# A change to a kernel

A Trainium2 kernel in Tile. Each change is traced through the code before it is run; then its result is given, and at the end why.

## The inputs

From the reference program:

~~~python
D_MODEL = 4096
BATCH = 1
SEQ = 256
DEPTH = 2
N_EVEN = (DEPTH + 1) // 2
N_ODD = DEPTH // 2
EPS = 1e-6
ROPE_THETA = 500000.0
HEAD_DIM = 128
ROT_DIM = HEAD_DIM // 4
S5_WIDTH = D_MODEL // 4
S5_GROUP = 16
S5_GROUPS = S5_WIDTH // S5_GROUP
S5_STATE = 64
DIL_PATTERNS = ((128, 1), (512, 4), (2048, 16))
N_DIL = len(DIL_PATTERNS)
DIL_HEADS = D_MODEL // 512
DIL_WIDTH = DIL_HEADS * HEAD_DIM
EVEN_IN = 2 * S5_WIDTH + 3 * N_DIL * DIL_WIDTH + DIL_WIDTH
EVEN_MIX = S5_WIDTH + DIL_WIDTH
MLA_HEADS = D_MODEL // HEAD_DIM
MLA_NOPE = HEAD_DIM - ROT_DIM
MLA_V = HEAD_DIM
Q_RANK = 1536
KV_RANK = 512
IDX_HEADS = D_MODEL // 128
IDX_DIM = 128
IDX_TOPK_MAX = 256
Q_BLOCK = 128
C_WIDTH = MLA_HEADS * MLA_V
ODD_IN = Q_RANK + KV_RANK + ROT_DIM + IDX_DIM + IDX_HEADS + C_WIDTH
kernel_name = 'hybrid_s5_dilated_dsa_trunk'
~~~

The reference program's inputs, by name, type and shape:

~~~text
x: float32 [1, 256, 4096]
even_norm: float32 [1, 4096]
even_w_in: float32 [1, 4096, 12288]
s5_lambda_re: float32 [1, 64, 64]
s5_lambda_im: float32 [1, 64, 64]
s5_log_step: float32 [1, 64]
s5_b_re: float32 [1, 64, 64, 16]
s5_b_im: float32 [1, 64, 64, 16]
s5_c_re: float32 [1, 64, 16, 64]
s5_c_im: float32 [1, 64, 16, 64]
s5_d: float32 [1, 1024]
s5_glu_w: float32 [1, 1024, 1024]
s5_glu_b: float32 [1, 1024]
even_w_out: float32 [1, 2048, 4096]
odd_norm: float32 [1, 4096]
odd_w_in: float32 [1, 4096, 6336]
mla_q_norm: float32 [1, 1536]
mla_kv_norm: float32 [1, 512]
idx_k_norm: float32 [1, 128]
mla_w_uq: float32 [1, 1536, 4096]
mla_w_uk: float32 [1, 512, 32, 96]
mla_w_uv: float32 [1, 512, 32, 128]
idx_w_q: float32 [1, 1536, 4096]
odd_w_out: float32 [1, 4096, 4096]
final_norm: float32 [4096]
~~~

## The kernel

This version passes the check below. Parts that the changes do not touch are left out, as marked.

~~~python
import math
import numpy as np
import concourse.bass as bass
import concourse.tile as tile
from concourse import mybir
F32 = mybir.dt.float32
F32R = mybir.dt.float32r
I32 = mybir.dt.int32
AF = mybir.ActivationFunctionType
OP = mybir.AluOpType
D = 4096
L = 256
EPS = 1e-6
# ... lines 14 to 47 left out
def _blocks(n):
    k = -(-n // 512)
    out, o = [], 0
    for i in range(k):
        w = min(-(-n // (k * 16)) * 16, n - o)
        out.append((o, w))
        o += w
    return out
def head_cols(h):
    c = []
    for g in range(3):
        for j in range(2):
            b = 2 * S5W + g * 3 * 1024 + j * 1024 + h * HD
            c.append(np.arange(b, b + HD))
    for g in range(3):
        b = 2 * S5W + g * 3 * 1024 + 2 * 1024 + h * HD
        c.append(np.arange(b, b + HD))
    b = 2 * S5W + 9 * 1024 + h * HD
    c.append(np.arange(b, b + HD))
    return np.concatenate(c)
def column_plan():
    plan = {}
    plan['even_in'] = ([np.arange(0, 1024)] + [head_cols(h) for h in range(NH_E)]
                       + [np.arange(1024, 2048)])
    cq = np.arange(0, QR)
    rest = np.arange(QR, QR + KVR + ROT + HD + NH)
    gate = np.arange(QR + KVR + ROT + HD + NH, 6336)
# ... lines 75 to 81 stand in the diff
    for g in range(8):
        c = []
        for h in range(4 * g, 4 * g + 4):
            c += [np.arange(h * HD + ROT, (h + 1) * HD), np.arange(h * HD, h * HD + ROT)]
        uq.append(np.concatenate(c))
    plan['uq'] = uq
    plan['uk'] = [np.arange(g * 384, (g + 1) * 384) for g in range(8)]
    plan['uv'] = [np.arange(g * 512, (g + 1) * 512) for g in range(8)]
    return plan
PER_STEP = {'uq': 2, 'uk': 2, 'uv': 2}
EVEN_OUT_K = list(range(8, 15)) + list(range(0, 8)) + [15]
def pack_weight(w, chunks, kper, korder=None):
    kt = w.shape[0] // 128
    korder = korder or list(range(kt))
    w3 = w.reshape(kt, 128, w.shape[1])
    out = []
    for cols in chunks:
        for s in range(0, kt, kper):
            blk = w3[korder[s:s + kper]][:, :, cols]
            out.append(blk.transpose(1, 0, 2).reshape(-1))
    return np.concatenate(out)
def lay_out(inp):
    f = {k: np.asarray(v) for k, v in inp.items()}
    a = {}
    x = f['x'][0]
    a['xtok'] = np.ascontiguousarray(x)
    a['xT'] = np.ascontiguousarray(x.T.reshape(8, 4, 128, L).transpose(0, 2, 1, 3).reshape(8, 128, 4 * L))
    plan = column_plan()
    a['w_even_in'] = pack_weight(f['even_w_in'][0], plan['even_in'], 1)
    a['w_glu'] = pack_weight(f['s5_glu_w'][0], plan['glu'], 1)
    a['w_even_out'] = pack_weight(f['even_w_out'][0], plan['even_out'], 1, EVEN_OUT_K)
    a['w_odd_in'] = pack_weight(f['odd_w_in'][0], plan['odd_in'], 1)
    a['w_iq'] = pack_weight(f['idx_w_q'][0], plan['iq'], 1)
# ... lines 115 to 121 stand in the diff
    put('ge', f['even_norm'][0].reshape(32, 128).T)
    put('go', f['odd_norm'][0].reshape(32, 128).T)
    put('gq', f['mla_q_norm'][0].reshape(12, 128).T)
    put('gkv', f['mla_kv_norm'][0].reshape(4, 128).T)
    def pairs(v):
        return v.reshape(NPAIR, 128).T
    put('lre', pairs(f['s5_lambda_re'][0]))
    put('lim', pairs(f['s5_lambda_im'][0]))
    put('lst', pairs(np.repeat(f['s5_log_step'][0][:, None], 64, 1)))
    put('sd', f['s5_d'][0].reshape(8, 128).T)
    put('nv', np.concatenate([np.arange(16), 16 * np.arange(16)]).astype(np.float32)[None])
    inv = (500000.0 ** (-np.arange(0, ROT, 2) / ROT)).astype(np.float32)
    ang = np.arange(L, dtype=np.float32)[:, None] * inv[None]
    c, s = np.cos(ang.astype(np.float64)).astype(np.float32), np.sin(ang.astype(np.float64)).astype(np.float32)
    rope = np.concatenate([c, c, -s, s], 1).reshape(2, 128, 64).transpose(1, 0, 2).reshape(128, 128)
    put('rope', rope)
    a['sp'] = sp
    i = np.arange(128)[:, None]
    j = np.arange(128)[None, :]
    mk = np.zeros((128, 3, 256), np.float32)
    for g, dil in enumerate((1, 4, 16)):
        same = (i - j) % dil == 0
        if g == 0:
            off = (i + 128 - j) <= 128
        else:
            off = same
        mk[:, g, :128] = np.where(off & same, 0.0, NEG)
        mk[:, g, 128:] = np.where((j <= i) & same, 0.0, NEG)
    a['mk'] = mk.reshape(128, 768)
    a['ident'] = np.eye(128, dtype=np.float32)
    def blockdiag(re, im):
        o = np.zeros((128, NPAIR, 2, 32), np.float32)
        for r, v in enumerate((re, im)):
# ... lines 155 to 158 left out
    a['bpad'] = np.ascontiguousarray(
# ... lines 160 to 163 left out
    a['gfin'] = f['final_norm'].reshape(1, D)
    return {k: np.ascontiguousarray(v) for k, v in a.items()}
SHAPES = {
    'xtok': (L, D), 'xT': (8, 128, 1024), 'w_even_in': (D * 12288,), 'w_glu': (1024 * 1024,),
    'w_even_out': (2048 * D,), 'w_odd_in': (D * 6336,), 'w_iq': (QR * D,), 'w_uq': (QR * D,),
    'w_uk': (KVR * 3072,), 'w_uv': (KVR * D,), 'w_odd_out': (D * D,), 'sp': (128, SPW),
    'mk': (128, 768), 'ident': (128, 128), 'bpad': (8, 128, 256), 'cpad': (128, 2048),
    'glub': (1, 1024), 'gkidx': (1, HD), 'gfin': (1, D),
}
class Chunk:
    def __init__(self, name, w, off, ks, kper, ncols, act, evac, req=None, begin=None):
# ... lines 175 to 180 stand in the diff
    def add(self, gen, rate=1.0, first=False):
        j = [gen, rate, 0.0, False]
        self.jobs.insert(0, j) if first else self.jobs.append(j)
        return j
    def step(self, j):
        if j[3]:
            return
        try:
# ... lines 189 to 192 left out
    def advance(self):
        for j in list(self.jobs):
# ... lines 195 to 198 left out
    def finish(self, j):
        while not j[3]:
            self.step(j)
def build(nc, t, debug=None, marks=None):
    with tile.TileContext(nc) as tc:
        _build(nc, tc, t, debug, marks)
def _build(nc, tc, t, debug, marks):
    from contextlib import ExitStack
    ctx = ExitStack()
    with ctx:
        cp = ctx.enter_context(tc.tile_pool(name="const", bufs=1))
        big = ctx.enter_context(tc.tile_pool(name="big", bufs=1))
        st = ctx.enter_context(tc.tile_pool(name="stream", bufs=1))
        ps = ctx.enter_context(tc.tile_pool(name="psum", bufs=1, space=bass.MemoryType.PSUM))
        dr = ctx.enter_context(tc.tile_pool(name="dram", bufs=1, space=bass.MemoryType.DRAM))
        ctx.enter_context(tc.manual_schedule())
        V, A, G, T, DMA = nc.vector, nc.scalar, nc.gpsimd, nc.tensor, nc.sync
        banks = [ps.tile([128, 512], F32, name=f"bank{i}") for i in range(8)]
        x2d = dr.tile([L, D], F32, name="x2d") if debug is None or 'x2' not in debug else debug['x2']
        gated = dr.tile([128, 2, D], F32, name="gated") if debug is None or 'gate' not in debug else debug['gate']
        main_set = list(range(6))
        side_set = [6, 7]
        rot = {'main': 0, 'side': 0}
        def side_bank():
            b = banks[side_set[rot['side'] % len(side_set)]]
# ... lines 224 to 227 left out
        mhalf = cp.tile([128, 2], F32, name="mhalf")
        rstd = cp.tile([128, 2], F32, name="rstd")
        ss = cp.tile([128, 2, 8], F32, name="ss")
        tmp2 = cp.tile([128, 4, 2], F32, name="tmp2")
# ... lines 232 to 235 left out
        steps = []
        side = Side()
        def add_chunk(c):
            n = len(c.ks) // c.kper
            for i in range(n):
                steps.append((c, i, i == 0, i == n - 1))
        raw, hl = {}, {}
        def dma(i):
            c, s, _, _ = steps[i]
            wd = c.kper * c.ncols
            r = st.tile([128, wd], F32, name="wr", tag="wr", bufs=3)
            o = c.off + s * 128 * wd
            DMA.dma_start(r, t[c.w][o:o + 128 * wd].rearrange("(p c) -> p c", p=128))
            raw[i] = r
        def split(i):
# ... lines 251 to 258 stand in the diff
        def matmul(i):
            c, s, first, last = steps[i]
            if first:
                nb = len(c.blocks)
# ... lines 263 to 287 stand in the diff
                V.tensor_tensor(lo, src, hi.bitcast(F32), op=OP.subtract)
            else:
                A.activation(hi, src, AF.Copy, scale=scale)
                V.scalar_tensor_tensor(lo, src, scale, hi.bitcast(F32), op0=OP.mult, op1=OP.subtract)
        def rsqrt(y, v):
            G.tensor_tensor(y, v, mhalf, op=OP.pow)
            a = tmp2[:, 3, :]
            G.tensor_tensor(a, y, y, op=OP.mult)
            G.tensor_tensor(a, a, v, op=OP.mult)
            G.tensor_scalar(a, a, -0.5, 1.5, op0=OP.mult, op1=OP.add)
            G.tensor_tensor(y, y, a, op=OP.mult)
        def total(v, sums):
            m = sums.shape[2]
            if m == 1:
                G.tensor_copy(v, sums[:, :, 0])
            else:
                G.tensor_tensor(v, sums[:, :, 0], sums[:, :, 1], op=OP.add)
                for k in range(2, m):
                    G.tensor_tensor(v, v, sums[:, :, k], op=OP.add)
        def rstd_of(y, sums, n):
            v = tmp2[:, 0, :]
            total(v, sums)
            G.tensor_scalar(v, v, 1.0 / n, EPS, op0=OP.mult, op1=OP.add)
            rsqrt(y, v)
        def factor_of(f, sums, n):
            v, r2 = tmp2[:, 1, :], tmp2[:, 2, :]
            total(v, sums)
            G.tensor_scalar(v, v, 1.0 / n, None, op0=OP.mult)
            G.tensor_tensor(r2, rstd, rstd, op=OP.mult)
            G.tensor_tensor(v, v, r2, op=OP.mult)
            G.tensor_scalar(v, v, EPS, None, op0=OP.add)
            rsqrt(f, v)
            G.tensor_tensor(f, f, rstd, op=OP.mult)
        def evac_scaled(c, dst, scale):
            k = 0
            for q in range(2):
                for b, (o, n) in enumerate(c.blocks):
                    src = c.banks[q][b][:, :n]
                    d = dst(q)[:, o:o + n]
                    if k % 2 == 0:
                        if scale is None:
                            A.activation(d, src, AF.Copy)
                        else:
                            A.activation(d, src, AF.Copy, scale=scale[:, q:q + 1])
                    else:
                        if scale is None:
                            V.tensor_copy(d, src)
                        else:
                            V.tensor_scalar(d, src, scale[:, q:q + 1], None, op0=OP.mult)
                    k += 1
        def rope_to(eng, v, m1, m2, tab_c, tab_s):
            eng.tensor_tensor(m1, v, tab_c, op=OP.mult)
            eng.tensor_tensor(m2[..., 0:16], v[..., 16:32], tab_s[..., 0:16], op=OP.mult)
            eng.tensor_tensor(m2[..., 16:32], v[..., 0:16], tab_s[..., 16:32], op=OP.mult)
            eng.tensor_tensor(v, m1, m2, op=OP.add)
        def rope_tabs(n):
            c = rope[:, :, None, 0:32].to_broadcast([128, 2, n, 32])
            s = rope[:, :, None, 32:64].to_broadcast([128, 2, n, 32])
            return c, s
        ep = ctx.enter_context(ExitStack())
        e = ep.enter_context(tc.tile_pool(name="even", bufs=1))
        xh = big.tile([128, 32, L], F32R, name="xh", tag="xh")
        xl = big.tile([128, 32, L], F32R, name="xl", tag="xl")
# ... lines 351 to 357 left out
        def x_dma(i, k0=0, k1=4):
            if k0 == 0:
                xpiece[i] = e.tile([128, 1024], F32, name="xp", tag="SP", bufs=2)
            DMA.dma_start(xpiece[i][:, k0 * L:k1 * L], t['xT'][i][:, k0 * L:k1 * L])
        def x_split(i, k0=0, k1=4):
            p = xpiece[i]
            for k in range(k0, k1):
                kt = 4 * i + k
# ... lines 366 to 372 stand in the diff
                DMA.dma_start(g, xt[:, :, i * 1024:(i + 1) * 1024])
                yield
                yield
                for q in range(2):
                    A.activation(g[:, q], g[:, q], AF.Square, accum_out=ss[:, q, i:i + 1])
                    yield
            rstd_of(rstd, ss[:, :, 0:4], D)
            yield
        s5 = {}
# ... lines 382 to 400 left out
        def bp_dma(b4):
            bp = e.tile([128, 4, 2, 32], F32, name="bp")
            DMA.dma_start(bp, t['bpad'][b4].rearrange("p (a r c) -> p a r c", a=4, r=2))
            bps[b4] = bp
        def s5_tables(b4):
# ... lines 406 to 409 left out
            kk, z = w['m2'][:, 0], w['m2'][:, 1]
# ... lines 411 to 461 left out
            tm = w['n2'][:, 0]
            crb = cr[:, :, None].to_broadcast([128, 4, 32])
            cib = ci[:, :, None].to_broadcast([128, 4, 32])
            G.tensor_tensor(bb[:, 0], bp[:, :, 0], crb, op=OP.mult)
            G.tensor_tensor(tm, bp[:, :, 1], cib, op=OP.mult)
            G.tensor_tensor(bb[:, 0], bb[:, 0], tm, op=OP.subtract)
            G.tensor_tensor(bb[:, 1], bp[:, :, 1], crb, op=OP.mult)
            G.tensor_tensor(tm, bp[:, :, 0], cib, op=OP.mult)
            G.tensor_tensor(bb[:, 1], bb[:, 1], tm, op=OP.add)
# ... lines 471 to 473 left out
            for r in range(2):
                T.transpose(bk[:, r * 128:(r + 1) * 128], bb[:, r].rearrange("p a c -> p (a c)"), ident)
            for j in range(4):
                rows = slice(32 * j, 32 * j + 32)
                A.activation(bt2[rows, b4 % 2, j], bk[rows, 0:256].rearrange("p (r s) -> p r s", r=2), AF.Copy)
            yield
        def s5_angle_table(p):
            ab = s5['ab', p // 4]
            q = p % 4
            tab = e.tile([128, 2, 16, 16], F32, name="tab", bufs=2)
            n2 = e.tile([128, 2, 16, 16], F32, name="n2", tag="n2")
            a2 = ab[:, :, q, 16:32]
            bc = ab[:, 0, q, 0:16]
            bs = ab[:, 1, q, 0:16]
            G.tensor_tensor(tab, a2[:, :, :, None].to_broadcast([128, 2, 16, 16]),
                            bc[:, None, None, :].to_broadcast([128, 2, 16, 16]), op=OP.mult)
            for r in range(2):
                G.tensor_tensor(n2[:, r], a2[:, 1 - r, :, None].to_broadcast([128, 16, 16]),
                                bs[:, None, :].to_broadcast([128, 16, 16]), op=OP.mult)
            G.tensor_tensor(tab[:, 0], tab[:, 0], n2[:, 0], op=OP.subtract)
# ... lines 494 to 499 stand in the diff
            DMA.dma_start(cpad, t['cpad'].rearrange("p (a r c) -> p a r c", a=NPAIR, r=2))
            dt, lr, mag = tiny("s5dt"), tiny("s5lr"), tiny("s5mag")
            ta, tb, a, b = tiny("s5ta"), tiny("s5tb"), tiny("s5a"), tiny("s5b")
            ki = e.tile([128, NPAIR], I32, name="s5ki")
            s5.update(lr=lr, mag=mag, ta=ta, tb=tb)
            pexp(dt, spc('lst'), a, b, ki)
            yield
            V.tensor_scalar(lr, spc('lre'), -1e-4, None, op0=OP.min)
            V.tensor_tensor(ta, lr, dt, op=OP.mult)
            pexp(mag, ta, a, b, ki)
            yield
            V.tensor_tensor(ta, spc('lim'), dt, op=OP.mult)
            V.tensor_scalar(b, ta, 1.0 / TWO_PI, RND, op0=OP.mult, op1=OP.add)
            V.tensor_scalar(b, b, -RND, None, op0=OP.add)
            V.scalar_tensor_tensor(ta, b, -C1, ta, op0=OP.mult, op1=OP.add)
            V.scalar_tensor_tensor(ta, b, -C2, ta, op0=OP.mult, op1=OP.add)
            V.tensor_scalar(a, ta, RND10, None, op0=OP.add)
            V.tensor_scalar(a, a, -RND10, None, op0=OP.add)
            V.tensor_tensor(tb, ta, a, op=OP.subtract)
            V.scalar_tensor_tensor(tb, b, -C3, tb, op0=OP.mult, op1=OP.add)
            V.tensor_copy(ta, a)
            V.tensor_scalar(cpad[:, :, 1], cpad[:, :, 1], -1.0, None, op0=OP.mult)
            yield
            for _ in s5_tables(0):
                yield
        def s5_main(stage):
            for i in range(4):
                bk = side_bank()
                for k in range(2):
                    ct = 2 * i + k
                    for q in range(2):
                        T.transpose(bk[:, k * L + q * 128:k * L + (q + 1) * 128],
                                    stage[:, q, ct * 128:(ct + 1) * 128], ident)
                A.activation(yT[:, 2 * i:2 * i + 2, :], bk.rearrange("p (k c) -> p k c", k=2), AF.Copy)
# ... lines 534 to 536 left out
            for b4 in range(8):
# ... lines 538 to 541 left out
                for j in range(4):
# ... lines 543 to 560 left out
                    mg = s5['mag'][:, p:p + 1].to_broadcast([128, L])
                    for r in range(2):
                        V.tensor_tensor_scan(sc[:, r], mg, m1[:, r], 0.0, op0=OP.mult, op1=OP.add)
                    sf = e.tile([128, 2, L], F32, name="sf", bufs=4)
# ... lines 565 to 569 left out
                    sfs.append(sf)
# ... lines 571 to 573 left out
                for r in range(2):
                    for j in range(4):
                        rows = slice(32 * j, 32 * j + 32)
                        T.matmul(bk[rows, :L], cpad[:, 4 * b4 + j, r, :], sfs[j][:, r, :], start=(r == 0), stop=(r == 1))
# ... lines 578 to 582 left out
                A.activation(g1, y, AF.Square)
                V.tensor_scalar(g1, g1, 0.044715, 1.0, op0=OP.mult, op1=OP.add)
                V.tensor_tensor(g1, g1, y, op=OP.mult)
                A.activation(g2, g1, AF.Tanh, scale=math.sqrt(2.0 / math.pi))
                V.scalar_tensor_tensor(y, g2, 1.0, y, op0=OP.add, op1=OP.mult)
                yield
            cur['yh'] = big.tile([128, 8, L], F32R, name="yh", tag="mha")
            cur['yl'] = big.tile([128, 8, L], F32R, name="yl", tag="mla")
            for k in range(0, 8, 2):
# ... lines 592 to 605 stand in the diff
            yield
            S = e.tile([128, 3, 384], F32, name="S", tag="SP", bufs=2)
            qk = {}
            def tr(g):
                bk = side_bank()
                for a in range(2):
                    for q in range(2):
                        T.transpose(bk[:, a * L + q * 128:a * L + (q + 1) * 128],
                                    stage[:, q, (2 * g + a) * 128:(2 * g + a + 1) * 128], ident)
                o = e.tile([128, 2, L], F32, name="qkT", bufs=2)
                A.activation(o, bk.rearrange("p (a c) -> p a c", a=2), AF.Copy)
                qk[g] = o
            def score(g):
                bk = side_bank()
                o = qk.pop(g)
                T.matmul(bk[:, 0:128], o[:, 0, 0:128], o[:, 1, 0:128], start=True, stop=True)
                T.matmul(bk[:, 128:384], o[:, 0, 128:256], o[:, 1, :], start=True, stop=True)
# ... lines 623 to 634 left out
            V.tensor_reduce(sm[:, 0], mx, op=OP.max, axis=mybir.AxisListType.X)
            V.tensor_scalar(sm[:, 0], sm[:, 0], -SCALE, None, op0=OP.mult)
            A.activation(S[:, :, 0:128], S[:, :, 0:128], AF.Exp, bias=sm[:, 0, 0:1], scale=SCALE,
                         accum_out=sm[:, 1, 0:1])
            A.activation(S[:, :, 128:384], S[:, :, 128:384], AF.Exp, bias=sm[:, 0, 1:2], scale=SCALE,
                         accum_out=sm[:, 1, 1:2])
# ... lines 641 to 652 left out
            for g in range(3):
                T.matmul(bk[:, 0:128], PT[:, g, 0:128], stage[:, 0, 768 + g * 128:896 + g * 128],
                         start=(g == 0), stop=(g == 2))
            for g in range(3):
                for a in range(2):
                    T.matmul(bk[:, 128:256], PT[:, g, 128 + a * 128:256 + a * 128],
# ... lines 659 to 666 left out
            for q in range(2):
                T.transpose(bk[:, q * 128:(q + 1) * 128], ob[:, q], ident)
            split_to(mhb[:, h, :], mlb[:, h, :], bk[:, :L])
            yield
        cur = {}
        def act_x(k):
            return xh[:, k, :], xl[:, k, :]
        woff = 0
        def req_u(k):
            while cur['xdone'] < k // 4:
                side.step(cur['x'])
        def x_gen():
            cur['xdone'] = 0
            for i in range(1, 8):
                if i + 1 < 8:
                    x_dma(i + 1)
                x_split(i, 0, 2)
                yield
                x_split(i, 2, 4)
                cur['xdone'] = i
# ... lines 687 to 694 stand in the diff
            side.finish(s5['prep'])
            stage = e.tile([128, 2, 1024], F32, name="ustage", tag="A")
            evac_scaled(c, lambda q: stage[:, q], rstd)
            s5['job'] = side.add(s5_main(stage), 0.55)
        add_chunk(Chunk('u', 'w_even_in', 0, list(range(32)), 1, 1024, act_x, evac_u, req=req_u, begin=begin_u))
        woff = D * 1024
        def evac_head(h):
            def f(c):
                if h > 0:
                    side.finish(cur['head'])
                stage = e.tile([128, 2, 1280], F32, name="hstage", tag="A")
                evac_scaled(c, lambda q: stage[:, q], rstd)
                cur['head'] = side.add(even_head(h, stage), 0.65, first=True)
            return f
        for h in range(NH_E):
            add_chunk(Chunk(f'h{h}', 'w_even_in', woff, list(range(32)), 1, 1280, act_x, evac_head(h)))
            woff += D * 1280
        def evac_z(c):
            side.finish(cur['head'])
            side.finish(s5['job'])
            z = e.tile([128, 2, 1024], F32, name="z", tag="A")
            evac_scaled(c, lambda q: z[:, q], rstd)
            cur['z'] = z
            def silu():
                for q in range(2):
                    for b in range(2):
                        zz = z[:, q, b * 512:(b + 1) * 512]
                        th = e.tile([128, 512], F32, name="zt", tag="tab", bufs=2)
                        A.activation(th, zz, AF.Tanh, scale=0.5)
                        V.scalar_tensor_tensor(zz, th, 1.0, zz, op0=OP.add, op1=OP.mult)
                        yield
            cur['zj'] = side.add(silu(), 1.0)
        add_chunk(Chunk('z', 'w_even_in', woff, list(range(32)), 1, 1024, act_x, evac_z))
        def begin_glu():
            gb = e.tile([128, 1024], F32, name="gb", tag="SP", bufs=2)
            DMA.dma_start(gb, t['glub'].to_broadcast([128, 1024]))
            cur['gb'] = gb
        def evac_glu(c):
            side.finish(cur['zj'])
            z, gb = cur['z'], cur['gb']
            for q in range(2):
                for b in range(2):
                    src = c.banks[q][b]
                    th = e.tile([128, 512], F32, name="gt", tag="tab", bufs=2)
                    V.tensor_tensor(th, src, gb[:, b * 512:(b + 1) * 512], op=OP.add)
                    A.activation(th, th, AF.Tanh, scale=0.5)
                    zz = z[:, q, b * 512:(b + 1) * 512]
                    V.scalar_tensor_tensor(zz, th, 1.0, zz, op0=OP.add, op1=OP.mult)
            mha = big.tile([128, 8, L], F32R, name="mha", tag="mha")
            mla = big.tile([128, 8, L], F32R, name="mla", tag="mla")
# ... lines 745 to 750 stand in the diff
                    bk = side_bank()
                    for k in range(2):
                        ct = 2 * i + k
                        for q in range(2):
                            T.transpose(bk[:, k * L + q * 128:k * L + (q + 1) * 128],
                                        z[:, q, ct * 128:(ct + 1) * 128], ident)
                    tm = e.tile([128, 2, L], F32, name="am", tag="m1")
                    V.scalar_tensor_tensor(tm, bk.rearrange("p (k c) -> p k c", k=2), 0.125,
                                           yT[:, 2 * i:2 * i + 2, :], op0=OP.mult, op1=OP.mult)
                    split_to(mha[:, 2 * i:2 * i + 2, :], mla[:, 2 * i:2 * i + 2, :], tm)
                    cur['adone'] = 2 * i + 2
                    yield
            cur['aj'] = side.add(aout(), 1.0)
        add_chunk(Chunk('glu', 'w_glu', 0, list(range(8)), 1, 1024,
                        lambda k: (cur['yh'][:, k, :], cur['yl'][:, k, :]), evac_glu, begin=begin_glu))
        x2h, x2l = {}, {}
        def act_mix(k):
            if k < 8:
                return cur['mha'][:, k, :], cur['mla'][:, k, :]
            return mhb[:, k - 8, :], mlb[:, k - 8, :]
        def req_mix(k):
            if k < 8:
                while cur['adone'] <= k or (k == 7 and not cur['aj'][3]):
                    side.step(cur['aj'])
        xres = {}
        def req_eo(i):
            def f(k):
                req_mix(k)
                if k == (7 if i == 0 else 9):
                    r = e.tile([128, 2, 1024], F32, name="x2s", tag="AB"[i % 2])
                    DMA.dma_start(r, t['xtok'].rearrange("(t p) c -> p t c", p=128)[:, :, i * 1024:(i + 1) * 1024])
                    xres[i] = r
            return f
        def evac_eo(i):
            def f(c):
                if i >= 2:
                    side.finish(cur['x2j', i - 2])
                if i == 0:
                    cur['x2h'] = big.tile([128, 32, L], F32R, name="x2h", tag="xh")
                    cur['x2l'] = big.tile([128, 32, L], F32R, name="x2l", tag="xl")
# ... lines 791 to 797 left out
                def g():
                    for q in range(2):
                        sq = e.tile([128, 1024], F32, name="sq", tag="SP", bufs=2)
                        A.activation(sq, r[:, q], AF.Square, accum_out=ss[:, q, i:i + 1])
                    yield
                    for u in range(4):
                        bk = side_bank()
                        for k in range(2):
                            ct = 2 * u + k
                            for q in range(2):
                                T.transpose(bk[:, k * L + q * 128:k * L + (q + 1) * 128],
                                            r[:, q, ct * 128:(ct + 1) * 128], ident)
                        for k in range(2):
                            kt = 8 * i + 2 * u + k
                            split_to(cur['x2h'][:, kt, :], cur['x2l'][:, kt, :], bk[:, k * L:(k + 1) * L], spc('go', kt))
                        cur['x2done'] = 8 * i + 2 * u + 2
                        yield
                    if i == 3:
                        rstd_of(rstd, ss[:, :, 0:4], D)
                        yield
                cur['x2j', i] = side.add(g(), 0.5)
            return f
        for i in range(4):
            add_chunk(Chunk(f'eo{i}', 'w_even_out', i * 2048 * 1024, EVEN_OUT_K, 1, 1024, act_mix, evac_eo(i),
                            req=req_eo(i)))
# ... lines 823 to 832 left out
            o = od['stack'].enter_context(tc.tile_pool(name="odd", bufs=1))
# ... lines 834 to 869 left out
            def g():
                for q in range(2):
                    sq = o.tile([128, 1152], F32, name="sq")
                    A.activation(sq, stage[:, q], AF.Square, accum_out=ss[:, q, 0:1])
                yield
                yield from cq_split(stage, 0, 9, 0, norm_col)
            od['j1'] = side.add(g(), 0.5)
        def evac_a2(c):
# ... lines 878 to 885 left out
            def g():
                for q in range(2):
                    sq = o.tile([128, 1152], F32, name="sq")
                    A.activation(sq[:, 0:384], stage[:, q, 0:384], AF.Square, accum_out=ss[:, q, 1:2])
                    A.activation(sq[:, 0:512], stage[:, q, c_kv:c_kr], AF.Square, accum_out=ss[:, q, 2:3])
                    A.activation(sq[:, 0:128], stage[:, q, c_ki:c_wi], AF.Square, accum_out=ss[:, q, 3:4])
                factor_of(fq, ss[:, :, 0:2], QR)
                factor_of(fkv, ss[:, :, 2:3], KVR)
                factor_of(fki, ss[:, :, 3:4], HD)
                yield
                yield from cq_split(stage, 0, 3, 9, norm_col)
                kn = o.tile([128, 2, HD], F32, name="kn")
                for q in range(2):
                    V.tensor_scalar(stage[:, q, c_kv:c_kr], stage[:, q, c_kv:c_kr], fkv[:, q:q + 1], None, op0=OP.mult)
                    V.tensor_scalar(krope[:, q], stage[:, q, c_kr:c_ki], rstd[:, q:q + 1], None, op0=OP.mult)
                    V.scalar_tensor_tensor(kn[:, q], stage[:, q, c_ki:c_wi], fki[:, q:q + 1], od['gki'],
                                           op0=OP.mult, op1=OP.mult)
                    V.tensor_scalar(wi[:, q], stage[:, q, c_wi:c_wi + 32], rstd[:, q:q + 1],
                                    (NH ** -0.5) * (HD ** -0.5), op0=OP.mult, op1=OP.mult)
                r1 = o.tile([128, 2, 32], F32, name="r1")
                r2 = o.tile([128, 2, 32], F32, name="r2")
                rope_to(G, krope, r1, r2, rope[:, :, 0:32], rope[:, :, 32:64])
                rope_to(G, kn[:, :, 0:32], r1, r2, rope[:, :, 0:32], rope[:, :, 32:64])
                yield
                yield from cq_split(stage, c_kv, 4, 12, norm_col)
                bk = side_bank()
                for q in range(2):
                    T.transpose(bk[:, q * 128:(q + 1) * 128], kn[:, q], ident)
                A.activation(kiT, bk[:, :L], AF.Copy)
                yield
            od['j2'] = side.add(g(), 0.5)
        off = 0
        add_chunk(Chunk('a1', 'w_odd_in', 0, list(range(32)), 1, 1152, act_x2, evac_a1, req=req_x2))
        off = D * 1152
# ... lines 920 to 930 left out
                def g():
                    yield
                    for q in range(2):
                        for b in range(2):
                            v = xg[:, q, b * 512:(b + 1) * 512]
                            th = o.tile([128, 512], F32, name="th", bufs=2)
                            A.activation(th, v, AF.Tanh, scale=0.5)
                            V.scalar_tensor_tensor(v, th, 1.0, v, op0=OP.add, op1=OP.mult)
                            yield
                        G.dma_start(gated[:, q, i * 1024:(i + 1) * 1024], xg[:, q])
# ... lines 941 to 966 left out
                        V.tensor_scalar(od['acc'][:, s0:s1], rl[:, s0:s1], w, None, op0=OP.mult)
                    else:
                        V.scalar_tensor_tensor(od['acc'][:, s0:s1], rl[:, s0:s1], w, od['acc'][:, s0:s1],
                                               op0=OP.mult, op1=OP.add)
# ... lines 971 to 982 left out
        def begin_iq(i):
            def f():
                if i == 0:
                    side.finish(od['j2'])
                    od['acc'] = od['p'].tile([128, 384], F32, name="iacc")
# ... lines 988 to 990 left out
        def evac_iq(i):
            def f(c):
# ... lines 993 to 997 left out
                r1 = o.tile([128, 2, 8, 32], F32, name="ir1")
                r2 = o.tile([128, 2, 8, 32], F32, name="ir2")
# ... lines 1000 to 1007 left out
        def topk():
# ... lines 1009 to 1011 left out
            acc, cm = od['acc'], od['mk']
# ... lines 1013 to 1076 left out
        def evac_uv(g):
            def f(c):
# ... lines 1079 to 1083 left out
                gt = u['p'].tile([128, 2, 512], F32, name="gt", bufs=3)
# ... lines 1085 to 1087 left out
        def evac_uq(g):
            def f(c):
# ... lines 1090 to 1092 left out
                r1 = p.tile([128, 2, 4, 32], F32, name="ur1")
                r2 = p.tile([128, 2, 4, 32], F32, name="ur2")
# ... lines 1095 to 1100 left out
        def mla_all():
            p = u['p']
            st_ = {}
            def s_tr(h):
                q4, ks = u['q', h // 4], u['k'][h // 4 % 2]
# ... lines 1106 to 1138 left out
            def s_pv(h):
# ... lines 1140 to 1142 left out
                v, gt = u['v', h // 4], u['g', h // 4]
                hs = slice((h % 4) * 128, (h % 4 + 1) * 128)
                T.matmul(bk[:, 0:128], PT[:, 0:128], v[:, 0, hs], start=True, stop=True)
                T.matmul(bk[:, 128:256], PT[:, 128:256], v[:, 0, hs], start=True, stop=False)
                T.matmul(bk[:, 128:256], PT[:, 256:384], v[:, 1, hs], start=False, stop=True)
                ob = p.tile([128, 2, 128], F32, name="uob", bufs=2)
                for q in range(2):
                    V.scalar_tensor_tensor(ob[:, q], bk[:, q * 128:(q + 1) * 128], sm[:, 3, q:q + 1], gt[:, q, hs],
# ... lines 1151 to 1153 left out
            def s_ot(h):
                ob = st_.pop(('ob', h))
                bk = side_bank()
                for q in range(2):
                    T.transpose(bk[:, q * 128:(q + 1) * 128], ob[:, q], ident)
# ... lines 1159 to 1168 left out
                    h = k - i
                    if 0 <= h < NH:
                        stages[i](h)
                        yield
        for g in range(8):
            add_chunk(Chunk(f'uk{g}', 'w_uk', g * KVR * 384, list(range(4)), 2, 384, act_kv, evac_uk(g), begin=begin_uk(g)))
            add_chunk(Chunk(f'uv{g}', 'w_uv', g * KVR * 512, list(range(4)), 2, 512, act_kv, evac_uv(g)))
            add_chunk(Chunk(f'uq{g}', 'w_uq', g * QR * 512, list(range(12)), 2, 512, act_cq, evac_uq(g)))
# ... lines 1177 to 1201 stand in the diff
                if i == 1:
# ... lines 1203 to 1243 stand in the diff
        x_dma(0, 1, 4)
        dma(1)
        x_dma(1)
        dma(2)
        DMA.dma_start(ident, t['ident'])
        G.memset(mhalf, -0.5)
        x_split(0, 0, 1)
        split(0)
        x_split(0, 1, 4)
        split(1)
        n = len(steps)
        for i in range(n):
            c, s, first, last = steps[i]
# ... lines 1257 to 1260 left out
            if first and c.begin:
                c.begin()
            if not first:
                side.advance()
            if c.req:
                for kk in range(c.kper):
                    c.req(c.ks[s * c.kper + kk])
            matmul(i)
            if last:
                c.evac(c)
        if 'stack' in u:
            u['stack'].close()
# ... lines 1273 to 1285 left out
~~~

## The check

Each version is built for the chip and then run in the instruction-level simulator with its race detector on. The run must end, and the outputs must be finite and agree with the reference within bounds. A version can fail by a data race, a semaphore race, a deadlock, NaN or inf, wrong values, a read of memory that it has not written, or a refusal by the build. The simulator fills memory that was never written with NaN and refuses most reads of bytes that still belong to an earlier tile. Tile gives a tile its slot at its first write; tiles of one tag take their slots in the order in which the code first writes them, while other ready work may be reordered; a deadlock over slots is found when the kernel is built.

## Change 1, to the kernel above

~~~diff
--- before.py
+++ after.py
@@ -75,7 +75,7 @@
     plan['odd_in'] = ([cq[:1152], np.concatenate([cq[1152:], rest])]
                       + [gate[i * 1024:(i + 1) * 1024] for i in range(4)])
     plan['even_out'] = [np.arange(i * 1024, (i + 1) * 1024) for i in range(4)]
-    plan['odd_out'] = plan['even_out']
+    plan['odd_out'] = plan['even_out'][:3] + [np.arange(3072, 3584), np.arange(3584, 4096)]
     plan['iq'] = plan['even_out']
     plan['glu'] = [np.arange(1024)]
     uq = []
@@ -115,7 +115,8 @@
     a['w_uq'] = pack_weight(f['mla_w_uq'][0], plan['uq'], 2)
     a['w_uk'] = pack_weight(f['mla_w_uk'][0].reshape(KVR, -1), plan['uk'], 2)
     a['w_uv'] = pack_weight(f['mla_w_uv'][0].reshape(KVR, -1), plan['uv'], 2)
-    a['w_odd_out'] = pack_weight(f['odd_w_out'][0], plan['odd_out'], 1)
+    a['w_odd_out'] = np.concatenate([pack_weight(f['odd_w_out'][0], plan['odd_out'][:3], 1),
+                                     pack_weight(f['odd_w_out'][0], plan['odd_out'][3:], 2)])
     sp = np.zeros((128, SPW), np.float32)
     def put(n, v):
         sp[:, SP[n][0]:SP[n][1]] = v
@@ -175,6 +176,7 @@
         self.name, self.w, self.off, self.ks, self.kper, self.ncols = name, w, off, ks, kper, ncols
         self.act, self.evac, self.req, self.begin = act, evac, req, begin
         self.blocks = _blocks(ncols)
+        self.defer, self.mid = 0, None
 class Side:
     def __init__(self):
         self.jobs = []
@@ -251,8 +253,12 @@
             c = steps[i][0]
             wd = c.kper * c.ncols
             r = raw.pop(i)
-            h = st.tile([128, wd], F32R, name="wh", tag="wh", bufs=3)
-            l = st.tile([128, wd], F32R, name="wl", tag="wl", bufs=3)
+            if c.defer and steps[i][1] >= len(c.ks) // c.kper - c.defer:
+                h = u['f'].tile([128, wd], F32R, name="dh", bufs=c.defer)
+                l = u['f'].tile([128, wd], F32R, name="dl", bufs=c.defer)
+            else:
+                h = st.tile([128, wd], F32R, name="wh", tag="wh", bufs=3)
+                l = st.tile([128, wd], F32R, name="wl", tag="wl", bufs=3)
             A.activation(h, r, AF.Copy)
             V.tensor_tensor(l, r, h.bitcast(F32), op=OP.subtract)
             hl[i] = (h, l)
@@ -263,25 +269,38 @@
                 c.banks = [[banks[main_set[(rot['main'] + q * nb + b) % len(main_set)]] for b in range(nb)]
                            for q in range(2)]
                 rot['main'] += 2 * nb
-            h, l = hl.pop(i)
+            hls = hl.pop(i)
+            n = len(c.ks) // c.kper
+            if not c.defer or s < n - c.defer:
+                for q in range(2):
+                    products(c, s, q, hls)
+                return
+            c.kept = getattr(c, 'kept', []) + [(s, hls)]
+            products(c, s, 0, hls)
+            if last:
+                c.mid(c)
+                for s, hls in c.kept:
+                    products(c, s, 1, hls)
+        def products(c, s, q, hls):
+            h, l = hls
             h0 = None
-            for q in range(2):
-                tok = slice(q * 128, (q + 1) * 128)
-                for kk in range(c.kper):
-                    xh, xl = c.act(c.ks[s * c.kper + kk])
-                    f0 = first and kk == 0
-                    l0 = last and kk == c.kper - 1
-                    b0 = kk * c.ncols
-                    for b, (o, n) in enumerate(c.blocks):
-                        acc = c.banks[q][b][:, :n]
-                        m = T.matmul(acc, xh[:, tok], h[:, b0 + o:b0 + o + n], start=f0, stop=False)
-                        h0 = h0 or m
-                        T.matmul(acc, xh[:, tok], l[:, b0 + o:b0 + o + n], start=False, stop=False)
-                    for b, (o, n) in enumerate(c.blocks):
-                        acc = c.banks[q][b][:, :n]
-                        m = T.matmul(acc, xl[:, tok], h[:, b0 + o:b0 + o + n], start=False, stop=l0)
+            tok = slice(q * 128, (q + 1) * 128)
+            n = len(c.ks) // c.kper
+            for kk in range(c.kper):
+                xh, xl = c.act(c.ks[s * c.kper + kk])
+                f0 = s == 0 and kk == 0
+                l0 = s == n - 1 and kk == c.kper - 1
+                b0 = kk * c.ncols
+                for b, (o, n_) in enumerate(c.blocks):
+                    acc = c.banks[q][b][:, :n_]
+                    m = T.matmul(acc, xh[:, tok], h[:, b0 + o:b0 + o + n_], start=f0, stop=False)
+                    h0 = h0 or m
+                    T.matmul(acc, xh[:, tok], l[:, b0 + o:b0 + o + n_], start=False, stop=False)
+                for b, (o, n_) in enumerate(c.blocks):
+                    acc = c.banks[q][b][:, :n_]
+                    m = T.matmul(acc, xl[:, tok], h[:, b0 + o:b0 + o + n_], start=False, stop=l0)
             if marks is not None:
-                marks.append((c.name, s, h0.ins.name if hasattr(h0,'ins') else h0.name, m.ins.name if hasattr(m,'ins') else m.name, c.kper*2*3*sum(n/2.4+2.5 for _,n in c.blocks)))
+                marks.append((c.name, s, h0.ins.name if hasattr(h0,'ins') else h0.name, m.ins.name if hasattr(m,'ins') else m.name, c.kper*3*sum(n_/2.4+2.5 for _,n_ in c.blocks)))
         def split_to(hi, lo, src, scale=None):
             if scale is None:
                 A.activation(hi, src, AF.Copy)
@@ -366,7 +385,7 @@
                 split_to(xh[:, kt, :], xl[:, kt, :], p[:, k * L:(k + 1) * L], spc('ge', kt))
         def sums_gen():
             xt = t['xtok'].rearrange("(t p) c -> p t c", p=128)
-            for _ in range(3):
+            for _ in range(7):
                 yield
             for i in range(4):
                 g = e.tile([128, 2, 1024], F32, name="xs", tag="A")
@@ -494,6 +513,8 @@
             G.tensor_tensor(tab[:, 1], tab[:, 1], n2[:, 1], op=OP.add)
             s5['tab', p] = tab.rearrange("p r a b -> p r (a b)")
         def s5_prep():
+            for _ in range(5):
+                yield
             DMA.dma_start(mk, t['mk'].rearrange("p (g c) -> p g c", g=3))
             bp_dma(0)
             G.memset(bt2, 0.0)
@@ -592,14 +613,16 @@
                 split_to(cur['yh'][:, k:k + 2, :], cur['yl'][:, k:k + 2, :], yT[:, k:k + 2, :], 0.5)
                 yield
         def even_head(h, stage):
-            rr = e.tile([128, 2, 2, 6, 32], F32, name="rr", tag="n2")
-            r1, r2 = rr[:, 0], rr[:, 1]
             zs = e.tile([128, 2, 128], F32, name="zs")
             mx = e.tile([128, 2, 3], F32, name="mx")
             sm = e.tile([128, 4, 2], F32, name="sm")
             v6 = stage[:, :, 0:768].rearrange("p t (n c) -> p t n c", n=6)[:, :, :, 0:32]
             c6, s6 = rope_tabs(6)
-            rope_to(G, v6, r1, r2, c6, s6)
+            for q in range(2):
+                rr = e.tile([128, 2, 6, 32], F32, name="rr", tag="n2")
+                rope_to(G, v6[:, q], rr[:, 0], rr[:, 1], c6[:, q], s6[:, q])
+                if q == 0:
+                    yield
             A.activation(zs, stage[:, :, 1152:1280], AF.Tanh, scale=0.5)
             V.scalar_tensor_tensor(zs, zs, 1.0, stage[:, :, 1152:1280], op0=OP.add, op1=OP.mult)
             yield
@@ -687,8 +710,8 @@
                 yield
         def begin_u():
             cur['xdone'] = 0
-            s5['prep'] = side.add(s5_prep(), 0.5)
-            cur['sums'] = side.add(sums_gen(), 0.68)
+            s5['prep'] = side.add(s5_prep(), 0.6)
+            cur['sums'] = side.add(sums_gen(), 0.8)
             cur['x'] = side.add(x_gen(), 0.6)
         def evac_u(c):
             side.finish(cur['sums'])
@@ -745,6 +768,7 @@
             cur['mha'], cur['mla'] = mha, mla
             cur['adone'] = 0
             def aout():
+                yield
                 yield
                 yield
                 for i in range(4):
@@ -1177,25 +1201,30 @@
         fin = {}
         def act_o(k):
             return u['oh'][:, k, :], u['ol'][:, k, :]
+        OUT_COLS = [(0, 1024), (1024, 2048), (2048, 3072), (3072, 3584), (3584, 4096)]
+        DEFER = 5
         def req_oo(i):
+            c0, c1 = OUT_COLS[i]
             def f(k):
-                p = u['p']
                 while u['odone'] <= k:
                     side.step(u['j'])
-                if k == 22:
+                if k == 20:
                     if i == 0:
+                        side.finish(u['j'])
+                        u['stack'].close()
+                        u['stack'] = ctx.enter_context(ExitStack())
+                        u['f'] = u['stack'].enter_context(tc.tile_pool(name="final", bufs=1))
                         for q in range(2):
                             for b in range(2):
                                 fin[q, b] = big.tile([128, 2048], F32, name=f"x3_{q}{b}",
                                                      tag=('mha', 'mla', 'mhb', 'mlb')[2 * q + b])
+                    p = u['f']
                     xd = x2d.rearrange("(t p) c -> p t c", p=128)
-                    for b in range(2):
-                        r = p.tile([128, 2, 512], F32, name="x2r", tag="gt", bufs=3)
-                        DMA.dma_start(r, xd[:, :, i * 1024 + b * 512:i * 1024 + (b + 1) * 512])
-                        fin['r', i, b] = r
-                    gf = p.tile([128, 1024], F32, name="gf", tag="v", bufs=3)
-                    DMA.dma_start(gf, t['gfin'][:, i * 1024:(i + 1) * 1024].to_broadcast([128, 1024]))
-                    fin['g', i] = gf
+                    r = p.tile([128, 2, c1 - c0], F32, name="x2r")
+                    DMA.dma_start(r, xd[:, :, c0:c1])
+                    gf = p.tile([128, c1 - c0], F32, name="gf", bufs=2)
+                    DMA.dma_start(gf, t['gfin'][:, c0:c1].to_broadcast([128, c1 - c0]))
+                    fin['r', i], fin['g', i] = r, gf
             return f
         def begin_oo(i):
             def f():
@@ -1203,41 +1232,57 @@
                     main_set[:] = list(range(8))
                     rot['main'] = 4
             return f
+        def out_col(q, c0, c1):
+            return fin[q, c0 // 2048][:, c0 % 2048:c0 % 2048 + c1 - c0]
+        def add_residual(c, i, q):
+            c0, c1 = OUT_COLS[i]
+            r, gf = fin['r', i][:, q], fin['g', i]
+            parts = []
+            for b, (o, n) in enumerate(c.blocks):
+                d = out_col(q, c0 + o, c0 + o + n)
+                V.tensor_tensor(d, c.banks[q][b][:, :n], r[:, o:o + n], op=OP.add)
+                sl = (c0 + o) // 512
+                A.activation(r[:, o:o + n], d, AF.Square, accum_out=ss[:, q, sl:sl + 1])
+                parts.append((d, gf[:, o:o + n]))
+            return parts
+        def finish_token(c, q):
+            for d, gg in add_residual(c, 4, q):
+                V.tensor_tensor(d, d, gg, op=OP.mult)
+            v, y, a = tmp2[:, 0, q:q + 1], rstd[:, q:q + 1], tmp2[:, 3, q:q + 1]
+            V.tensor_reduce(v, ss[:, q, :], op=OP.add, axis=mybir.AxisListType.X)
+            G.tensor_scalar(v, v, 1.0 / D, EPS, op0=OP.mult, op1=OP.add)
+            G.tensor_tensor(y, v, mhalf[:, 0:1], op=OP.pow)
+            G.tensor_tensor(a, y, y, op=OP.mult)
+            G.tensor_tensor(a, a, v, op=OP.mult)
+            G.tensor_scalar(a, a, -0.5, 1.5, op0=OP.mult, op1=OP.add)
+            G.tensor_tensor(y, y, a, op=OP.mult)
+            for k in range(4):
+                d = out_col(q, k * 1024, (k + 1) * 1024)
+                if k % 2 == 0:
+                    V.tensor_scalar(d, d, y, None, op0=OP.mult)
+                else:
+                    A.activation(d, d, AF.Copy, scale=y)
+                (DMA if k % 2 == 0 else A).dma_start(t['out'][q * 128:(q + 1) * 128, k * 1024:(k + 1) * 1024], d)
         def evac_oo(i):
             def f(c):
-                gf = fin.pop(('g', i))
-                parts = []
-                for q in range(2):
-                    d = fin[q, i // 2][:, (i % 2) * 1024:(i % 2 + 1) * 1024]
-                    for b in range(2):
-                        cs = slice(b * 512, (b + 1) * 512)
-                        r = fin['r', i, b][:, q]
-                        V.tensor_tensor(d[:, cs], c.banks[q][b], r, op=OP.add)
-                        A.activation(r, d[:, cs], AF.Square, accum_out=ss[:, q, 2 * i + b:2 * i + b + 1])
-                        parts.append((d[:, cs], gf[:, cs]))
+                if i == 4:
+                    finish_token(c, 1)
+                    return
+                parts = add_residual(c, i, 0) + add_residual(c, i, 1)
                 def g():
                     for d, gg in parts:
                         G.tensor_tensor(d, d, gg, op=OP.mult)
                         yield
-                if i < 3:
-                    fin['j'] = side.add(g(), 0.5)
-                    return
-                for d, gg in parts:
-                    V.tensor_tensor(d, d, gg, op=OP.mult)
-                rstd_of(rstd, ss, D)
-                for q in range(2):
-                    for k in range(4):
-                        d = fin[q, k // 2][:, (k % 2) * 1024:(k % 2 + 1) * 1024]
-                        if k % 2 == 0:
-                            V.tensor_scalar(d, d, rstd[:, q:q + 1], None, op0=OP.mult)
-                        else:
-                            A.activation(d, d, AF.Copy, scale=rstd[:, q:q + 1])
-                        (DMA if k % 2 == 0 else A).dma_start(
-                            t['out'][q * 128:(q + 1) * 128, k * 1024:(k + 1) * 1024], d)
+                fin['j'] = side.add(g(), 0.5)
             return f
-        for i in range(4):
-            add_chunk(Chunk(f'oo{i}', 'w_odd_out', i * D * 1024, list(range(32)), 1, 1024, act_o, evac_oo(i),
-                            req=req_oo(i), begin=begin_oo(i)))
+        off = 0
+        for i, (c0, c1) in enumerate(OUT_COLS):
+            c = Chunk(f'oo{i}', 'w_odd_out', off, list(range(32)), 1 if i < 3 else 2, c1 - c0, act_o, evac_oo(i),
+                      req=req_oo(i), begin=begin_oo(i))
+            if i == 4:
+                c.defer, c.mid = DEFER, lambda c: finish_token(c, 0)
+            add_chunk(c)
+            off += D * (c1 - c0)
         DMA.dma_start(sp, t['sp'])
         x_dma(0, 0, 1)
         dma(0)
~~~

### Trace

1. Hunks in order.
 - `odd_out` becomes five column groups; the last two are packed with kper 2.
 - `Chunk` gains `defer`, `mid`.
 - `split` puts a deferred step's weights in `u['f']` tags dh/dl.
 - `matmul` is divided into `matmul` and `products`; deferred steps run token 0 first, then `c.mid`, then token 1.
 - `sums_gen` waits 7 yields, `s5_prep` waits 5, and their rates change.
 - `even_head` ropes each token with its own `rr` (tag n2) and yields between the two.
 - `aout` gets one more yield.
 - `req_oo` closes the `u` pool at k == 20 and opens "final" (x2r, gf, dh, dl).
 - New `add_residual`, `finish_token`, `out_col`; `evac_oo` and chunk creation are rewritten.

2. Weight layout. The packed stream holds three groups of D*1024, then two of D*512. `off += D * (c1 - c0)` gives 0, D*1024, D*2048, D*3072, D*3584, with total D*D as in `SHAPES`. In a kper-2 step, `blk.transpose(1, 0, 2)` makes each partition row kk*512 + column. The kernel reads `wd = 1024`, `o = c.off + s * 128 * wd` and `b0 = kk * c.ncols`. Step 15 ends at 16*128*1024 = D*512, exactly the group's length. Layout and reads agree.

3. Accumulation flags. Do starts and stops still bracket each bank? For oo4, n = 16 and `s < n - c.defer` means s < 11. Trips 0..10 run both tokens; `f0 = s == 0 and kk == 0` starts each token's bank once. Trips 11..15 append `(s, hls)` and run token 0; at s = 15, kk = 1, `l0` closes token 0. Then `c.mid(c)` is issued and the kept list 11..15 runs token 1, again closing at s = 15. No step is lost or doubled. For other chunks `defer` is 0 and the old q-outer order stands.

4. Banks. `begin_oo` at i == 1 makes the main set eight banks with rot 4. oo1 takes 4..7, oo2 takes 0..3, oo3 (one block, two banks) takes 4 and 5, and oo4 takes 6 and 7. So V reads bank 6 in `finish_token(c, 0)` while the tensor engine writes bank 7. The Trainium skill's PSUM page says that different banks accessed by two engines run clean. Starts in separate banks cannot clear each other's bits. Side banks 6 and 7 have no user left: `side.finish(u['j'])` in oo0 ends the transposing job.

5. Deferred tiles. Could a kept weight be overwritten before token 1 reads it? `bufs=c.defer` is 5 and exactly five steps (11..15) allocate dh and dl, so no slot is reused. `split` tests `steps[i][1] >= 16 - 5`, the same boundary as `matmul`. `u['f']` exists by then because it is made in oo0, several chunks earlier than any split of oo4. A is the writer through `activation(h, r, ...)` and V through the subtraction, both before the matmuls.

6. Closing the `u` pool. Is a tile of it read afterwards? `side.finish(u['j'])` issues the remaining attention stages before `u['stack'].close()`. The uk/uv/uq chunks were evacuated before oo0. The allocation of `u['oh']`/`u['ol']`, read by `act_o` on later steps, is among lines left out. Two of 32 columns by L at 4 bytes are 64 KiB, the size of the big pool's xh and xl, so residence there is plausible but not shown. The new pool's first writes reuse released space, and the waits for that come from Tile's releases. The second close at the end acts on the new stack.

7. Space. final: x2r 2*1024*4 = 8192; gf 2*4096 = 8192; dh 5*4096 = 20480; dl 20480; total 57344 bytes. big: two of 32768 plus four of 8192 = 98304. stream: nine slots of 1280*4 = 46080. Together 201728 bytes of about 212992, leaving 11264 for const tiles, whose printed members are small; the complete const list is not printed. No shortage is shown.

8. x2r and gf reuse. x2r has one slot; chunk i's DMA at k == 20 follows the evacuation of chunk i-1, whose V read and A Square are already issued, so the wait points backward. With kper 2, `c.req` visits both k, so k == 20 is met at s = 10. gf has two slots: gf of oo2 needs oo0's multiplies issued. Four parts at rate 0.5 end within about ten steps of oo1. gf of oo4 needs oo2's four multiplies, run in oo3 before s = 10: nine or ten advances at 0.5 give four or five steps. The count is close. Each step issues its multiply before its yield, so four steps suffice; by the advance at s = 10 ten have run, giving five. The wait therefore does not point forward.

9. Are oo3's multiplies by gf issued before the final scale? oo3 gives two parts; in oo4 fifteen advances at 0.5 give seven steps, all before `c.mid` at s = 15. Thus every column of `d` carries gf before `V.tensor_scalar(d, d, y, ...)`, and oo4's own parts are multiplied in `finish_token`.

10. Sum of squares. `sl = (c0 + o) // 512` yields 0..5 for oo0..oo2, 6 and 7 for the last two, so all eight ss columns of a token are written before `V.tensor_reduce`. Operands are [128,8] in, [128,1] out. G works only on SBUF; `mhalf[:, 0:1]`, `tmp2` and `rstd` slices are [128,1] and written earlier. `out_col(q, 3072, 4096)` maps to fin[q,1] columns 1024..2047, inside the tile. Mean, pow and the Newton step repeat the earlier formulas.

11. `even_head`. `v6[:, q]` is [128,6,32], `rr[:, 0]` likewise, and `c6[:, q]` drops the token axis of the broadcast. Could the new yield tangle tag n2 with `s5_angle_table`? Each rr is fully used before its yield, and the angle table's n2 has no yield inside, so their lifetimes do not interleave. Whether `w['n2']` shares this tag across a yield is in left-out lines. All rope work on q = 1 precedes the head's transposes.

12. Delays. `evac_u` calls `side.finish` on sums and prep, so rstd, mk and bt2 exist before use whatever the rates. `aout`'s extra yield is covered by `while cur['adone'] <= k`.

13. Weighing. The riskiest new access is the multiply and scale of `d` by `finish_token` for token 0 while token 1 still accumulates; separate banks 6 and 7 and the already drained gf job close it. Remaining doubt lies in unseen lines: the home of oh/ol, const size and tag n2. The forecast is that the version passes.

Verdict before the run: it passes the check (chance of passing: 82 in 100).

### Result

The version passed the check.

## Why change 1 passed

A near version deadlocked:

~~~text
DeadlockException: Deadlock detected!
Tile n2_2938 (needed by I-2940, InstTensorTensor from kernel.py::510) is waiting for a slot of tag 'n2' (without tag= or offset=, a tile's tag is its name) of pool 'even' (bufs=1); all of that tag's slots are held by rr_2929.
Tile wr_3172 (needed by I-3173, InstDMACopy from kernel.py::250) is waiting for a slot of tag 'wr' (without tag= or offset=, a tile's tag is its name) of pool 'stream' (bufs=3); all of that tag's slots are held by wr_3062, wr_3103, wr_3134.
If the tiles on a line above must be live at the same time, raise bufs= for their tag or give some of them another tag.
  line 1328, in kernel: build(nc, t)
[cut]
~~~

From that version to this one:

~~~diff
--- before.py
+++ after.py
@@ -614,6 +614,4 @@
                 yield
         def even_head(h, stage):
-            rr = e.tile([128, 2, 2, 6, 32], F32, name="rr", tag="n2")
-            r1, r2 = rr[:, 0], rr[:, 1]
             zs = e.tile([128, 2, 128], F32, name="zs")
             mx = e.tile([128, 2, 3], F32, name="mx")
@@ -621,7 +619,9 @@
             v6 = stage[:, :, 0:768].rearrange("p t (n c) -> p t n c", n=6)[:, :, :, 0:32]
             c6, s6 = rope_tabs(6)
-            rope_to(G, v6[:, 0], r1[:, 0], r2[:, 0], c6[:, 0], s6[:, 0])
-            yield
-            rope_to(G, v6[:, 1], r1[:, 1], r2[:, 1], c6[:, 1], s6[:, 1])
+            for q in range(2):
+                rr = e.tile([128, 2, 6, 32], F32, name="rr", tag="n2")
+                rope_to(G, v6[:, q], rr[:, 0], rr[:, 1], c6[:, q], s6[:, q])
+                if q == 0:
+                    yield
             A.activation(zs, stage[:, :, 1152:1280], AF.Tanh, scale=0.5)
             V.scalar_tensor_tensor(zs, zs, 1.0, stage[:, :, 1152:1280], op0=OP.add, op1=OP.mult)
~~~

The place most easily broken is the one-slot tag `n2` of pool `even`. `even_head` takes it for `rr`, and `s5_angle_table` takes it for its own `n2`; both run as side jobs interleaved at each `yield`, and both issue on G.

The near version allocated one `rr` for both tokens and put a `yield` between its two `rope_to` calls. At that `yield` the other job could write `n2` first, as `G.tensor_tensor(n2[:, r], ...)` does. That write needs the slot held by `rr`, while the slot is freed only after the second `rope_to`, issued later on G. The message names the pair: `n2_2938`, needed by I-2940, waits while `rr_2929` holds the slot. The `wr` line is likely the backlog behind it.

In this version `rr = e.tile([128, 2, 6, 32], ...)` stands inside `for q in range(2)`. Each tile's last use precedes the `yield`, and `s5_angle_table` has no `yield` between its first and last use of `n2`. Every wait on the slot between these two therefore points to instructions already issued. Before change 1 one `rope_to` covered both tokens with no `yield` inside.

The rule, from the message and the code: with each engine's order fixed by `tc.manual_schedule()`, a slot of a `bufs=1` tag must not be held across a `yield` at which another job takes that tag by a write on the engine that issues the holder's later uses.

On a chip. No chip run of this version is shown, and a pass in the simulator leaves that open.

The trace in hindsight. The forecast was right. Step 11 decided it: each `rr` is finished before its `yield`, and the angle table has none inside. Step 13 nevertheless ranked `finish_token` as the riskiest place.

Step 8 is false in "gf of oo4 needs oo2's four multiplies, run in oo3 before s = 10" and "The count is close". gf of oo4 is requested in oo4 at s = 10, after 15 advances in oo3 and 10 in oo4, so 25 for four multiplies. It is gf of oo3 that is requested in oo3 at s = 10, and it needs oo1's.

Steps 6, 7 and 11 rested partly on left-out lines: the home of oh/ol, the const sizes, and the tag of `w['n2']`. The pass settles that the build found room and no slot cycle.

To carry over. When a `yield` is inserted between uses of a tile in a generator job under `tc.manual_schedule()`, check whether another interleaved job first-writes a tile of the same one-slot tag there, on the engine that issues the tile's later uses; if so, let the tile's last use come before the `yield`, or raise `bufs=` for the tag or give one of the tiles another tag.
